# A change to a kernel

A Trainium2 kernel in Tile. Each change is traced through the code before it is run; then its result is given, and at the end why.

## The inputs

From the reference program:

~~~python
D_MODEL = 1024
BATCH = 1
SEQ = 256
DEPTH = 2
D_MIX = D_MODEL
M_HEADS = 4
M_HEAD_DIM = D_MIX // 16
M_WIDTH = M_HEADS * M_HEAD_DIM
M_CHUNK = 64
M_QK_CONV = 4
C_WIDTH = D_MIX // 4
C_KERNEL = 31
A_HEADS = 4
A_HEAD_DIM = D_MIX // 16
A_WIDTH = A_HEADS * 2 * A_HEAD_DIM
Q_BLOCK = 128
SPLIT_SIZES = (M_WIDTH, M_WIDTH, M_WIDTH, M_WIDTH, M_HEADS, M_HEADS,
               C_WIDTH, C_WIDTH, A_WIDTH, A_WIDTH, A_WIDTH)
D_IN = 4 * M_WIDTH + 2 * M_HEADS + 2 * C_WIDTH + 3 * A_WIDTH
FF_DENSE = ((8 * D_MODEL // 3 + 127) // 128) * 128
N_EXPERTS = 8
TOP_K = 2
FF_EXPERT = 7 * D_MODEL // 2
N_DENSE = (DEPTH + 1) // 2
N_MOE = DEPTH // 2
PLE_DIM = 256
EPS = 1e-6
kernel_name = "hybrid_mlstm_conformer_diffattn_moe_trunk"
~~~

The reference program's inputs, by name, type and shape:

~~~text
x: float32 [1, 256, 1024]
p: float32 [2, 1, 256, 256]
mix_norm_g: float32 [2, 1024]
w_in: float32 [2, 1024, 3080]
b_igate: float32 [2, 4]
b_fgate: float32 [2, 4]
m_qk_conv_w: float32 [2, 4, 512]
m_out_norm_g: float32 [2, 256]
c_conv_w: float32 [2, 31, 256]
c_conv_b: float32 [2, 256]
c_ln_g: float32 [2, 256]
c_ln_b: float32 [2, 256]
a_q_norm_g: float32 [2, 64]
a_k_norm_g: float32 [2, 64]
a_lambda_q1: float32 [2, 64]
a_lambda_k1: float32 [2, 64]
a_lambda_q2: float32 [2, 64]
a_lambda_k2: float32 [2, 64]
a_subln_g: float32 [2, 128]
w_out: float32 [2, 1024, 1024]
ffn_norm_g: float32 [2, 1024]
dense_w_gate: float32 [1, 1024, 2816]
dense_w_up: float32 [1, 1024, 2816]
dense_w_down: float32 [1, 2816, 1024]
router_w: float32 [1, 1024, 8]
moe_w_gate: float32 [1, 8, 1024, 3584]
moe_w_up: float32 [1, 8, 1024, 3584]
moe_w_down: float32 [1, 8, 3584, 1024]
ple_norm_g: float32 [2, 1024]
w_ple_gate: float32 [2, 1024, 1024]
w_ple_proj: float32 [2, 256, 1024]
~~~

## The kernel

This version passes the check below. Parts that the changes do not touch are left out, as marked.

~~~python
import math
from contextlib import ExitStack
import numpy as np
import concourse.bass as bass
import concourse.tile as tile
from concourse import mybir
from concourse._compat import with_exitstack
F32 = mybir.dt.float32
F32R = mybir.dt.float32r
I32 = mybir.dt.int32
U32 = mybir.dt.uint32
AF = mybir.ActivationFunctionType
ALU = mybir.AluOpType
AX = mybir.AxisListType
S = 256
D = 1024
KT = D // 128
DEPTH = 2
NE = 8
# ... lines 20 to 26 stand in the diff
TAPS = 31
QTAPS = 4
P_MIXG, P_FFNG, P_PLEG = 0, 8, 16
P_QKW = 24
P_MOG = 40
P_CW = 42
P_CB = 104
P_LNG = 106
P_LNB = 108
P_AQ, P_AK, P_SUB = 110, 111, 112
P_LQ, P_LK = 113, 115
P_BF, P_BI = 117, 118
NPAR = 119
C_ID = 0
C_TRI = 128
C_IOTA = 256
C_TWICE = 384
C_FOLD = 512
C_EXP = 576
C_PLACE = 584
NCON = 592
ROWS = (4, 5, 0, 1, 6, 7, 2, 3)
@with_exitstack
def tile_trunk(ctx, tc, x, par, con, abias, wif, rw, pt, w1, w2, wgu, wdn, wpg, wpp, wm, gb, out):
    nc = tc.nc
    PSUM = bass.MemoryType.PSUM
    NRAW, NB, NHL = 5, 4, 3
    cst = ctx.enter_context(tc.tile_pool(name="cst", bufs=1))
    nrm = ctx.enter_context(tc.tile_pool(name="nrm", bufs=4))
    rawp = ctx.enter_context(tc.tile_pool(name="rawp", bufs=NRAW))
    hlp = ctx.enter_context(tc.tile_pool(name="hlp", bufs=NHL))
    big = ctx.enter_context(tc.tile_pool(name="big", bufs=1))
    ps = ctx.enter_context(tc.tile_pool(name="ps", bufs=1, space=PSUM))
    ctx.enter_context(tc.manual_schedule())
    def tok(t):
        return slice(128 * t, 128 * t + 128)
    LAT, AHEAD = 0.2, 1.2
    class Stream:
        def __init__(self, gen=None, pen=0):
            self.gen, self.pen = gen, pen
            self.t, self.e = 0.0, None
            self.next, self.names, self.bank = None, (), False
    class Engine:
        def __init__(self, queue, cost):
            self.queue, self.cost, self.clk = queue, cost, 0.0
        def __getattr__(self, op):
            fn = getattr(self.queue, op)
            def call(*args, **kw):
                tick(self, self.cost(op, args, kw))
                return fn(*args, **kw)
# ... lines 77 to 86 left out
    def act_cost(op, a, kw):
        c = 0.2 + size(*a[:2]) / 1400
        if len(a) > 2 and a[2] not in (AF.Copy, AF.Square, AF.Abs) and a[2] != tables[0]:
# ... lines 90 to 101 left out
    FAR = 1e9
# ... lines 103 to 110 left out
    held = {}
# ... lines 112 to 120 left out
        held[id(p)] = p, b
# ... lines 122 to 124 left out
    def rel(p):
        freeb.append((now(), held.pop(id(p))[1]))
    def advance(s):
        before, cur[0] = cur[0], s
# ... lines 129 to 136 left out
        if s.next is None and s in sides:
            sides.remove(s)
    def side(*gens, pen=0):
        for g in gens:
            s = Stream(g, pen)
            s.t, s.e = main.t, main.e
            sides.append(s)
# ... lines 144 to 153 left out
            if ready[n] > s.t:
                s.t, s.e = ready[n], pool
        t = max(s.next.clk, s.t + lat(s, s.next))
        return max(t, freeb[0][0] + LAT) if s.bank else t
    def best():
        c = [(estimate(s), s.pen, i, s.next, lambda s=s: advance(s)) for i, s in enumerate(sides)]
        c += [(t, pen, -1, act, lambda fn=fn: feed.advance(fn)) for t, pen, fn in feed.due()]
        t, _, _, e, fn = min(c, key=lambda v: v[:3], default=(FAR,) * 5)
        return t, e, fn
    def slot(until=0.0):
        while True:
            t, e, fn = best()
            if t > max(pe.clk, until) + (0.05 if e is pe else AHEAD):
                return
            fn()
    def force():
        t, e, fn = best()
        assert t < FAR
        fn()
    def emitted(*names):
        while any(n not in ready for n in names):
            force()
    def wait(*names):
        emitted(*names)
        t = max(ready[n] for n in names)
        if t > main.t:
            main.t, main.e = t, pool
            slot(main.t)
    def banks(n, shape, name):
        while len(freeb) < n + 1:
            force()
        return [bank(shape, name) for _ in range(n)]
    def drain():
        while sides:
            force()
    h = cst.tile([128, 2, D], F32, name="h")
    conT = cst.tile([128, NCON], F32, name="conT")
    parT = cst.tile([128, DEPTH, NPAR], F32, name="parT")
    rwT = cst.tile([128, KT, NE], F32, name="rwT")
    nc.sync.dma_start(conT[:, 0:128], con[:, 0:128])
    for f in range(2):
        nc.sync.dma_start(h[:, 0, 512 * f:512 * f + 512], x[:, 0, 512 * f:512 * f + 512])
    nc.sync.dma_start(parT, par)
    ident = conT[:, C_ID:C_ID + 128]
    tri = conT[:, C_TRI:C_TRI + 128]
    iota = conT[:, C_IOTA:C_IOTA + 128]
    twice = conT[:, C_TWICE:C_TWICE + 128]
    fold = conT[:, C_FOLD:C_FOLD + 64]
    experts = conT[:, C_EXP:C_EXP + NE]
# ... lines 203 to 215 stand in the diff
        if i and not (f == 0 and e % 2 == 0):
            MOE += [("d",) + FE[i - 1]]
        if f == NF - 1 and e % 2:
            MOE += [("d", e, f)]
    seq = []
    for L in range(DEPTH):
        for c in [w1[L, c] for c in (0, 4, 1, 2, 5, 3)] + [w2[L, c] for c in range(2)]:
            seq += [c[0], c[1]]
        if L % 2 == 0:
            down = iter(range(11))
            for f in range(6):
                seq += [wgu[c, k] for c in ((2 * f - 1, 2 * f) if f else (0,)) for k in range(2)]
                for g in ([f - 1] if f else []) + ([5] if f == 5 else []):
                    seq += [wdn[next(down)] for _ in range(2 if g else 1)]
        else:
            first_moe = len(seq)
            for kind, e, f in MOE:
                seq += [(e, f, u, k) for u in ((0, 1) if kind == "gu" else (2,)) for k in range(2)]
            last_moe = len(seq) - 2
        seq += [wpp[L]] + [wpg[L, f, k] for f in range(2) for k in range(2)]
    class Feed:
        def __init__(self):
            self.loaded = self.splitc = self.splitq = 0
            self.raws, self.half, self.hl = {}, [], []
            self.free = {"p": [3.0] * NRAW, "b": []}
            self.his, self.los = [(0.0, hlp)] * NHL, [(0.0, hlp)] * NHL
            self.tiles = {}
            self.dma = 3.7
            self.hold = len(seq)
            self.keep = False
            self.wide = (first_moe + 2, last_moe)
            self.order = None
        def pump(self, upto=None):
            while self.loaded < (upto or (len(seq) if self.order else first_moe)):
                which = next((w for w in "pb" if self.free[w]), None)
                if which is None:
                    return
                src = seq[self.loaded]
                if isinstance(src, tuple):
                    src = wm[(self.order[src[0]],) + src[1:]]
                self.dma = max(self.dma, self.free[which].pop(0)) + 2.65
                raw = (rawp if which == "p" else F[which]).tile([128, 2048], F32, name="raw" + which, tag="raw" + which)
                step = 1024 if self.loaded in (0, 1, first_moe, first_moe + 1, last_moe, last_moe + 1) else 2048
                for c in range(0, 2048, step):
                    nc.sync.dma_start(raw[:, c:c + step], src[:, c:c + step])
                self.raws[self.loaded] = raw, which, [self.dma + 2.0 - 1.3 * (1 - q) * (step == 1024) for q in range(2)]
                self.loaded += 1
        def advance(self, fn):
            before, cur[0] = cur[0], Stream()
# ... lines 265 to 268 left out
        def due(self):
            r = []
            if self.splitc < min(self.loaded, self.hold) and (self.splitq or self.his):
                t = self.raws[self.splitc][2][1 if self.whole() else self.splitq]
                pen = -3.0 if len(self.hl) + len(self.half) < 3 else 0.5
                r.append((max(act.clk, t, 0.0 if self.splitq else self.his[0][0] + LAT), pen, self.high))
            if self.half and not self.keep and (self.half[0][4] or self.los):
                t = max(dve.clk, self.half[0][3] + LAT, 0.0 if self.half[0][4] else self.los[0][0] + LAT)
                r.append((t, -3.0 if len(self.hl) < 1 else 0.5, self.low))
            return r
        def high(self):
# ... lines 280 to 288 left out
            act.activation(hi, r, AF.Copy)
            last = n * q + n == 2048
            self.half.append((hi, r, which if last else None, now(), q, i))
# ... lines 292 to 295 left out
        def low(self):
# ... lines 297 to 305 left out
            self.hl.append((hi, lo, now(), self.tiles.pop(i)[2] if n * q + n == 2048 else None))
            if which:
                self.free[which].append(now())
                self.pump()
        def take(self):
# ... lines 311 to 313 left out
            self.ends.append(last)
# ... lines 315 to 319 left out
        def done(self):
            pool = self.ends.pop(0)
            if pool:
                self.his.append((pe.clk, pool))
                self.los.append((pe.clk, hlp))
    feed = Feed()
# ... lines 326 to 345 left out
    def sweep(nq, nt, step, tmajor=False, hook=None):
        if not tmajor:
            for q in range(nq):
                hl = feed.take()
                for t in range(nt):
                    step(t, q, hl)
                    if t == nt - 1:
                        feed.done()
                    slot()
        else:
            hl = []
            for t in range(nt):
                for q in range(nq):
                    if t == 0:
                        hl.append(feed.take())
                    step(t, q, hl[q])
                    if t == nt - 1:
                        feed.done()
# ... lines 364 to 366 left out
    def splits(*parts):
        yield act
        for dh, _, src, g in parts:
            act.activation(dh, src, AF.Copy, scale=1.0 if g is None else g)
# ... lines 371 to 376 left out
    class Norm:
        def __init__(self, gcol, th, tl):
            self.g = gcol
            if tl:
                self.hi = big.tile([128, KT, S], F32R, name="nh", tag=th)
                self.lo = big.tile([128, KT, S], F32R, name="nl", tag=tl)
            else:
                self.hi, self.lo = big.tile([128, KT, S], F32, name="nf", tag=th), None
            self.r = nrm.tile([128, 2], F32, name="nr", tag="nr", bufs=2)
        def run(self, t):
            def turn(k4):
                p = bank([128, 4, 128], "ntp")
                for k in range(4):
                    pe.transpose(p[:, k], h[:, t, 128 * (4 * k4 + k):128 * (4 * k4 + k) + 128], ident)
                return p
            pp = []
            for k4 in range(KT // 4):
                if self.lo is not None or not pp:
                    yield pe
                    pp.append(turn(k4))
                    if self.lo is None:
                        yield pe
                        pp.append(turn(k4 + 1))
# ... lines 400 to 402 left out
                if self.lo is None:
                    yield act
                    for k in range(4):
                        act.activation(self.hi[:, ks[k], tok(t)], p[:, k], AF.Copy, scale=self.g[:, ks[k]:ks[k] + 1])
# ... lines 407 to 426 left out
        def side(self, t, after=True):
# ... lines 428 to 445 left out
    def mix(L, X, nxt, wk, leave):
        P = parT[:, L]
# ... lines 448 to 454 left out
        feed.pump(1)
# ... lines 456 to 458 left out
        feed.pump()
# ... lines 460 to 463 left out
        zpad = wk.tile([128, 2, TAPS - 1 + S], F32, name="zpad", tag="zpad", bufs=1)
        nc.gpsimd.memset(zpad[:, :, 0:TAPS - 1], 0.0)
        qkpad = wk.tile([128, 4, QTAPS - 1 + S], F32, name="qkpad", tag="u")
        nc.gpsimd.memset(qkpad[:, :, 0:QTAPS - 1], 0.0)
        rowt = wk.tile([36, S], F32, name="rowt", tag="rowt", bufs=1)
# ... lines 469 to 471 left out
        Y, C = {}, {}
        zacc = wk.tile([128, 2, S], F32, name="z", tag="z", bufs=1)
        def post_z(t):
# ... lines 475 to 482 left out
            for g in range(2):
                pe.transpose(p[:, g], sg[:, 1, 128 * g:128 * g + 128], ident)
            yield act
            act.activation(zpad[:, :, TAPS - 1 + 128 * t:TAPS - 1 + 128 * t + 128], p, AF.Copy)
            rel(p)
            set_ready(*n_(("z", t)))
        def conv():
            yield wh(act, ("z", 0), ("z", 1))
            for j in range(TAPS):
                for g in range(2):
                    w = P[:, P_CW + TAPS * g + j:P_CW + TAPS * g + j + 1]
                    if j == 0:
                        act.activation(zacc[:, g], zpad[:, g, j:j + S], AF.Identity, scale=w,
                                       bias=P[:, P_CB + g:P_CB + g + 1])
                    else:
                        dve.scalar_tensor_tensor(zacc[:, g], zpad[:, g, j:j + S], w, zacc[:, g],
# ... lines 499 to 501 left out
        def conv_norm(t):
            yield wh(pe, "conv")
            p = bank([128, 256], "pzn")
            for g in range(2):
                pe.transpose(p[:, 128 * g:128 * g + 128], zacc[:, g, tok(t)], ident)
# ... lines 507 to 523 left out
            for g in range(2):
                pe.transpose(p[:, g], zn[:, 128 * g:128 * g + 128], ident)
# ... lines 526 to 533 left out
        qT = wk.tile([128, 4, S], F32, name="qT", tag="qT", bufs=1)
        kT = wk.tile([128, 4, S], F32, name="kT", tag="kT", bufs=1)
# ... lines 536 to 538 left out
        def lam():
# ... lines 540 to 545 left out
            pe.matmul(p, lhsT=ones[0:64, :], rhs=lp, start=True, stop=True)
# ... lines 547 to 553 left out
        def post_qk(c, t, dst, gc):
# ... lines 555 to 569 left out
            dve.tensor_tensor(qc, qc, r[:, :, None].to_broadcast([128, 8, 64]), op=ALU.mult)
            yield pe
            p = bank([128, 4, 128], "pqt")
            for hd in range(4):
                pe.transpose(p[:, hd], u[:, 128 * hd:128 * hd + 128], ident)
            yield act
            act.activation(dst[:, :, tok(t)], p, AF.Copy, scale=P[:, gc:gc + 1])
            rel(p)
            set_ready(*n_(("T", c, t)))
        def attn(hd):
# ... lines 580 to 614 left out
            for b in range(3):
                pe.transpose(p[:, b], ac[:, b], ident)
            yield act
            act.activation(ac, p, AF.Copy)
# ... lines 619 to 641 left out
            for b in range(2):
                act.activation(yn[:, b], ya[:, b], AF.Copy, scale=r[:, b:b + 1])
# ... lines 644 to 646 left out
            for b in range(2):
                pe.transpose(p[:, 1 - b], yn[:, b], ident)
# ... lines 649 to 651 left out
        qk = wk.tile([128, 4, S], F32, name="qk", tag="qk", bufs=1)
        so = wk.tile([128, 2, 256], F32, name="so", tag="so", bufs=1)
        mx = wk.tile([4, S], F32, name="mx", tag="mx", bufs=1)
        cT = nrm.tile([128, 2, 4], F32, name="cT", tag="cT", bufs=1)
        em = nrm.tile([128, 2, 4], F32, name="em", tag="em", bufs=1)
        def gates():
# ... lines 658 to 661 left out
            pif = bank([128, S], "pif")
# ... lines 663 to 667 left out
            for t in range(2):
                yield when(dve, (X, t, "r"))
                dg = nrm.tile([128, 128], F32, name="dg", tag="dg", bufs=1)
                dve.tensor_scalar(dg, ident, X.of(t), None, op0=ALU.mult)
                yield pe
                pe.matmul(prr[:36, t], lhsT=ones[:, 0:36], rhs=dg, start=True, stop=True)
            yield act
            gp = wk.tile([36, S], F32, name="gp", tag="gp", bufs=1)
            act.activation(gp, prr[:36].rearrange("p a b -> p (a b)"), AF.Copy)
# ... lines 677 to 681 left out
            ig = wk.tile([4, S], F32, name="ig", tag="ig", bufs=1)
            ab = wk.tile([4, S], F32, name="ab", tag="wifh", bufs=1)
            lf = wk.tile([4, S], F32, name="lf", tag="wifl", bufs=1)
            yield act
            act.activation(ab, gp[0:4], AF.Abs, bias=bf)
            act.activation(ig, gp[32:36], AF.Copy)
# ... lines 688 to 701 left out
            for t in range(2):
                pe.transpose(p[:, t, :36], rowt[:, tok(t)], ident[:36, :36])
            yield act
            act.activation(cT, p[:, :, 0:4], AF.Copy)
# ... lines 706 to 708 left out
        def post_mqk(t):
            yield wh(pe, ("C", 4, t))
            p = bank([128, 4, 128], "pmqt")
            for g in range(4):
                pe.transpose(p[:, g], C[4, t][:, 128 * g:128 * g + 128], ident)
            yield act
            act.activation(qkpad[:, :, QTAPS - 1 + 128 * t:QTAPS - 1 + 128 * t + 128], p, AF.Copy)
            rel(p)
            set_ready(*n_(("T", 4, t)))
        def qkconv():
            for g in (0, 2, 1, 3):
                yield wh(act, ("T", 4, 0), ("T", 4, 1))
                for j in range(QTAPS):
                    w = P[:, P_QKW + QTAPS * g + j:P_QKW + QTAPS * g + j + 1]
                    if j == 0:
                        act.activation(qk[:, g], qkpad[:, g, j:j + S], AF.Copy, scale=w)
                        yield dve
                    else:
                        dve.scalar_tensor_tensor(qk[:, g], qkpad[:, g, j:j + S], w, qk[:, g],
# ... lines 728 to 732 left out
        def weights(hd):
# ... lines 734 to 736 left out
            pb = bank([128, S], "pb")
            pe.matmul(pb, lhsT=ident[0:4, hd:hd + 1].to_broadcast([4, 128]), rhs=mx, start=True, stop=True)
# ... lines 739 to 756 left out
        def read(t):
# ... lines 758 to 785 left out
            dve.tensor_tensor(ym, nd[:, :, 0:64], r[:, :, None].to_broadcast([128, 4, 64]), op=ALU.mult)
# ... lines 787 to 790 left out
            for g in range(2):
                pe.transpose(p[:, g], ym[:, 2 * g:2 * g + 2].rearrange("p a b -> p (a b)"), ident)
# ... lines 793 to 796 left out
        def copies(c, pp, *after):
            yield wh(act, *after)
            for t in range(2):
                C[c, t] = wk.tile([128, 512], F32, name="cc", tag="sb", bufs=2)
                act.activation(C[c, t], pp[t], AF.Copy, scale=X.of(t))
# ... lines 802 to 805 left out
        def copy_mv(pp):
            for t in range(2):
                yield act
                act.activation(v1[:, t, :, 0:64], pp[t][:, 0:256].rearrange("p (n w) -> p n w", n=4), AF.Copy,
# ... lines 810 to 813 left out
        def copy_av(pp):
            for t in range(2):
                yield act
                act.activation(av[:, t], pp[t], AF.Copy, scale=X.of(t))
# ... lines 818 to 824 left out
        cols(pz, X.xf, tmajor=True, hook=lambda t: side(post_z(t), pen=-1))
        Y["h"] = big.tile([128, KT, S], F32R, name="yh", tag="xh")
        Y["l"] = big.tile([128, KT, S], F32R, name="yl", tag="xl")
# ... lines 828 to 856 left out
    def dense(L, X, nxt):
        wk = F["wk"]
        acc = banks(4, [128, 512], "pdn")
        acc = [acc[0:2], acc[2:4]]
        H, SL = {}, {}
        def gate(f, t, g, w, last):
# ... lines 863 to 867 left out
            set_ready(("S", f, t))
        def up(f, t, u, w, bk):
            yield when(dve, ("S", f, t))
# ... lines 871 to 875 left out
            for k in range(n):
                pe.transpose(p[:, k], sl[:, 128 * k:128 * k + 128], ident)
# ... lines 878 to 884 left out
            def g(k, t):
                wait(("H", f, t))
                return H[f, t][0][:, k], H[f, t][1][:, k]
            return g
        def first(t):
            side(gate(0, t, pp[t][:, 0:256], 256, None), up(0, t, pp[t][:, 256:512], 256, pp[t]))
        pp = banks(2, [128, 512], "pg")
        cols(pp, X.xf, tmajor=True, hook=first)
        for f in range(1, 6):
            pg = banks(2, [128, 512], "pg")
            cols(pg, X.xf)
            side(*[gate(f, t, pg[t], 512, pg[t]) for t in range(2)])
            pu = banks(2, [128, 512], "pu")
            cols(pu, X.xf)
            side(*[up(f, t, pu[t], 512, pu[t]) for t in range(2)])
            rows(acc, hf(f - 1), 2 if f == 1 else 4, f == 1, False)
        wait(("H", 5, 0), ("H", 5, 1))
        N = nxt()
        rows(acc, hf(5), 4, False, True, tmajor=True, hook=lambda t: add_norm(acc, t, N))
        return N
    def moe(L, X, nxt):
        g = X.g
        top = cst.tile([128, 2, 8], F32, name="top")
        idx = cst.tile([128, 2, 8], U32, name="idx")
        idf = cst.tile([128, 2, 2], F32, name="idf")
        oh = cst.tile([128, 2, 2, NE], F32, name="oh")
        gt = cst.tile([128, 2, 2], F32, name="gt")
        ex = cst.tile([128, 2, 2], F32, name="ex")
        comb = cst.tile([128, 2, NE], F32, name="comb")
        selm = cst.tile([128, 2, NE], F32, name="selm")
        rm = cst.tile([128, 2, NE], F32, name="rm")
        ah = big.tile([128, 2, D], F32R, name="rh", tag="ah")
        al = big.tile([128, 2, D], F32R, name="rl", tag="xh")
        hg = big.tile([128, 2, D], F32, name="hg", tag="xl")
        def normed(t):
            for f in range(2):
                s = slice(512 * f, 512 * f + 512)
                yield when(dve, (X, t, "turned"))
                dve.tensor_tensor(hg[:, t, s], h[:, t, s], F["gain"][f], op=ALU.mult)
                yield when(act, (X, t, "r"))
                act.activation(ah[:, t, s], hg[:, t, s], AF.Copy, scale=X.of(t))
                yield when(dve, *[("ranks", 1) if f else ("order",)] * t)
                dve.scalar_tensor_tensor(al[:, t, s], hg[:, t, s], X.of(t), ah[:, t, s].bitcast(F32),
                                         op0=ALU.mult, op1=ALU.subtract)
                set_ready(("normed", t, f))
        def choose(t):
            yield when(pe, (X, t, 0))
            pl = bank([128, NE], "prl")
            for k in range(KT):
# ... lines 934 to 940 stand in the diff
            dve.max_index(idx[:, t], top[:, t], pl)
            rel(pl)
            dve.tensor_copy(idf[:, t], idx[:, t, 0:2])
            dve.tensor_scalar(oh[:, t, 0], experts, idf[:, t, 0:1], None, op0=ALU.is_equal)
            dve.scalar_tensor_tensor(selm[:, t], experts, idf[:, t, 1:2], oh[:, t, 0], op0=ALU.is_equal, op1=ALU.add)
            set_ready(("chosen", t))
        def combine(t):
            yield when(dve, ("SL", 0, 0), (X, t, "r"))
            e, q, c = ex[:, t], gt[:, t], comb[:, t]
            dve.tensor_scalar(e[:, 0:1], top[:, t, 1:2], top[:, t, 0:1], X.of(t), op0=ALU.subtract, op1=ALU.mult)
            yield pool
            pool.tensor_tensor(e[:, 0:1], euler, e[:, 0:1], op=ALU.pow)
            yield dve
            dve.tensor_scalar(e[:, 1:2], e[:, 0:1], 1.0, None, op0=ALU.add)
            dve.reciprocal(q[:, 0:1], e[:, 1:2])
            dve.tensor_tensor(q[:, 1:2], q[:, 0:1], e[:, 0:1], op=ALU.mult)
            dve.tensor_tensor(oh[:, t, 1], selm[:, t], oh[:, t, 0], op=ALU.subtract)
            dve.tensor_scalar(c, oh[:, t, 0], q[:, 0:1], None, op0=ALU.mult)
# ... lines 959 to 969 stand in the diff
            pr = bank([128, 3, NE], "prk")
            for t in range(2):
                yield when(pe, ("chosen", t), ("logits", 1))
                if t:
                    for t2 in range(2):
# ... lines 975 to 981 stand in the diff
                              key[:, :, None].to_broadcast([128, NE, NE]), op=ALU.is_gt)
            dve.tensor_reduce(place, sq, axis=AX.X, op=ALU.add)
            dve.tensor_tensor(perm, place[:, None, :].to_broadcast([128, NE, NE]),
                              places[:, :, None].to_broadcast([128, NE, NE]), op=ALU.is_equal)
            dve.tensor_tensor(sq, perm, experts[:, None, :].to_broadcast([128, NE, NE]), op=ALU.mult)
            dve.tensor_reduce(key, sq, axis=AX.X, op=ALU.add)
            dve.tensor_copy(order, key)
            set_ready(("order",))
            dve.tensor_tensor(rm, pr[:, 0:2], selm, op=ALU.mult)
            for t in range(2):
                permuted(rp, rm, t)
                set_ready(("ranks", t))
            yield when(dve, ("SL", 0, 0))
            dve.tensor_scalar(slots, place, float(MANY), 64.0, op0=ALU.is_lt, op1=ALU.mult)
            dve.tensor_tensor(key, pr[:, 2], slots, op=ALU.subtract)
            rel(pr)
            dve.tensor_reduce(cnt, key, axis=AX.X, op=ALU.max)
            dve.tensor_copy(cni, cnt)
            set_ready(("count",))
        def permuted(to, v, t):
            dve.tensor_tensor(sq, perm, v[:, t, None, :].to_broadcast([128, NE, NE]), op=ALU.mult)
            dve.tensor_reduce(to[:, t], sq, axis=AX.X, op=ALU.add)
        cnt = cst.tile([128, 1], F32, name="cnt")
        cni = cst.tile([128, 1], I32, name="cni")
        order = cst.tile([128, NE], I32, name="order")
        key = cst.tile([128, NE], F32, name="key")
        place = cst.tile([128, NE], F32, name="place")
        slots = cst.tile([128, NE], F32, name="slots")
        sq = cst.tile([128, NE, NE], F32, name="sq")
        perm = cst.tile([128, NE, NE], F32, name="perm")
        rp = cst.tile([128, 2, NE], F32, name="rp")
        cp = cst.tile([128, 2, NE], F32, name="cp")
        feed.hold, feed.keep = feed.splitc, True
        side(choose(0), choose(1), ranks(), pen=-3)
        side(normed(0), normed(1), pen=-1)
        side(combine(0), combine(1), pen=-2)
        XP, PT, HT, SL, Y, YS, WS = {}, {}, {}, {}, {}, {}, {}
        def gather(j2):
            n, _, own, cs = columns(j2)
            P = F["P"].tile([128, 2, 320], F32R, name="P", tag="P", bufs=1)
            for t in range(2):
                yield when(dve, ("ranks", t))
                for j, c, d in cs:
                    e = 2 * j2 + j
                    dve.tensor_scalar(P[:, t, c:d], (iota if SLOTS[e] == 128 else twice)[:, :d - c], rp[:, t, e:e + 1], None,
                                      op0=ALU.is_equal)
            for i in range(2):
                x = big.tile([128, KT // 2, n], F32R, name="gx", tag=("al", "xl")[i])
                for k in range(KT // 2):
                    XP[j2, KT // 2 * i + k] = x[:, k]
            side(*[part(j2, P, k) for k in range(KT)], pen=-3)
            PE2 = [P[:, :, own[j]:own[j] + 128] for j in range(2)]
            side(*[turned(2 * j2 + j, PE2[j]) for j in range(2)], pen=1)
            side(weigh(j2, PE2), pen=1)
        def part(j2, P, k):
            yield when(pe, ("normed", 0, k // 4), ("normed", 1, k // 4))
            n, win, _, _ = columns(j2)
            p = bank([128, 2, n // 2], "pgx")
            for i, a in enumerate((ah, al)):
                for t in range(2):
                    pe.matmul(p[:, i], lhsT=a[:, t, 128 * k:128 * k + 128], rhs=P[:, t, win[i]:win[i] + n // 2],
                              start=t == 0, stop=t == 1)
            yield act
            x = XP[j2, k]
            if n == 384:
                act.activation(x, p.rearrange("p a b -> p (a b)"), AF.Copy)
            else:
                act.activation(x.rearrange("p (j a c) -> p a j c", j=2, a=2),
                               p.rearrange("p a (j c) -> p a j c", j=2), AF.Copy)
            rel(p)
            set_ready(("X", j2, k))
        def tokens(e, k):
            x = XP[e // 2, k]
            if SLOTS[e] == 128:
                return x[:, 0:128], x[:, 256:384]
            return x[:, 128:256] if SLOTS[e ^ 1] == 128 else x[:, 128 * (e % 2):128 * (e % 2) + 128]
        def columns(j2):
            m = [SLOTS[2 * j2 + j] == 128 for j in range(2)]
            if not any(m):
                return 256, (64, 64), (0, 128), [(0, 0, 128), (1, 128, 256)]
            a, b = (0, 1) if m[0] else (1, 0)
            return 384, (64, 0), (64, 192) if m[0] else (192, 64), [(b, 0, 64), (a, 64, 192), (b, 192, 320)]
        def weigh(j2, P):
            yield when(pe, ("comb", 0), ("comb", 1))
            p = bank([128, 2, NE], "pws")
            for j in range(2):
                for t in range(2):
                    pe.matmul(p[:, j], lhsT=P[j][:, t].bitcast(F32), rhs=cp[:, t], start=t == 0, stop=t == 1)
            yield act
            w = F["P"].tile([128, 2, NE], F32, name="ws", tag="ws")
            act.activation(w, p, AF.Copy)
            rel(p)
            for j in range(2):
                WS[2 * j2 + j] = w[:, j, 2 * j2 + j:2 * j2 + j + 1]
                set_ready(("W", 2 * j2 + j))
        def turned(e, P):
            yield when(pe, ("X", e // 2, KT - 1))
            p = bank([128, 2, 128], "ppt")
# ... lines 1080 to 1086 stand in the diff
        def back(e, f, n):
            i = FE.index((e, f)) - n
            return [("HT",) + FE[i]] if i >= 0 else []
        def gate(e, f, pg):
            yield when(act, *back(e, f, 2))
            sl = F["P"].tile([128, 512], F32, name="msl", tag="msl")
            if SLOTS[e] == 128:
                act.activation(sl, pg, AF.Silu)
                rel(pg)
            else:
                p = yield from folded(pg)
                yield act
                sl = sl[:, :256]
                act.activation(sl, p, AF.Silu)
                rel(p)
            SL[e, f] = sl
            set_ready(("SL", e, f))
        def folded(pg):
            sg = F["P"].tile([128, 512], F32, name="msg", tag="msg")
            act.activation(sg, pg, AF.Copy)
            rel(pg)
            yield pe
            p = bank([128, 256], "pht")
            for k in range(4):
                pe.matmul(p[:, 64 * k:64 * k + 64], lhsT=sg[:, 128 * k:128 * k + 128], rhs=fold, start=True, stop=True)
            return p
        def up(e, f, pu):
            many = SLOTS[e] == 128
            if many:
                yield when(dve, ("SL", e, f))
                p = pu
            else:
                yield act
                p = yield from folded(pu)
                yield when(dve, ("SL", e, f))
            sl = SL.pop((e, f))
            dve.tensor_tensor(sl, sl, p, op=ALU.mult)
            rel(p)
            T = F["T"].tile([128, 4, 2, 128], F32R, name="mt", tag="mt")
            if many:
                yield pe
                p = bank([128, 4, 128], "pht")
                for k in range(4):
                    pe.transpose(p[:, k], sl[:, 128 * k:128 * k + 128], ident)
                yield from splits((T[:, :, 0], T[:, :, 1], p, None))
                rel(p)
            else:
                yield from splits((T[:, :, 0, 0:64], T[:, :, 0, 64:128], sl.rearrange("p (a b) -> p a b", a=4), None))
            HT[e, f] = T
            set_ready(("HT", e, f))
        def overflow():
            def part(src):
                r = F["P"].tile([128, 512], F32, name="or", tag="my", bufs=4)
                nc.sync.dma_start(r, src)
                return r
            cm = F["P"].tile([128, 2, NE, NF], F32, name="cm", tag="P", bufs=1)
            cn = F["P"].tile([128, 2, NE * NF], F32, name="cn", tag="msg")
            dve.tensor_tensor(rm, rm, slots[:, None, :].to_broadcast([128, 2, NE]), op=ALU.subtract)
            dve.scalar_tensor_tensor(rm, rm, 64.0, comb, op0=ALU.is_gt, op1=ALU.mult)
            for f in range(NF):
# ... lines 1147 to 1149 left out
            with tc.For_i(0, NE * NF, 1) as i:
                xf = []
                for t in range(2):
                    x = F["T"].tile([128, KT, 128], F32, name="oxf", tag="mt")
                    xf.append(x)
                    for k4 in range(2):
                        p = bank([128, 4, 128], "ogx")
                        for k in range(4):
                            s = slice(512 * k4 + 128 * k, 512 * k4 + 128 * k + 128)
                            pe.matmul(p[:, k], lhsT=ah[:, t, s].bitcast(F32), rhs=ident, start=True, stop=False)
                            pe.matmul(p[:, k], lhsT=al[:, t, s].bitcast(F32), rhs=ident, start=False, stop=True)
                        act.activation(x[:, 4 * k4:4 * k4 + 4], p, AF.Copy)
                        rel(p)
                pp = []
                for u in range(2):
                    pp.append([bank([128, 512], "ogu") for _ in range(2)])
# ... lines 1166 to 1170 left out
                for t in range(2):
                    sl = F["P"].tile([128, 512], F32, name="osl", tag="msl")
                    act.activation(sl, pp[0][t], AF.Silu)
                    dve.tensor_tensor(sl, sl, pp[1][t], op=ALU.mult)
                    rel(pp[0][t])
                    rel(pp[1][t])
                    p = bank([128, 4, 128], "oht")
                    for k in range(4):
                        pe.transpose(p[:, k], sl[:, 128 * k:128 * k + 128], ident)
                    hT.append(F["P"].tile([128, 4, 128], F32, name="ohs", tag="my", bufs=4))
                    act.activation(hT[t], p, AF.Copy)
                    rel(p)
                for n in range(2):
                    py = [bank([128, 512], "ody") for _ in range(2)]
                    for k in range(4):
                        c = 1024 * (k % 2) + 512 * n
                        r = part(w[i, 2, k // 2, :, c:c + 512])
                        for t in range(2):
                            pe.matmul(py[t], lhsT=hT[t][:, k], rhs=r, start=k == 0, stop=k == 3)
                    s = slice(512 * n, 512 * n + 512)
                    for t in range(2):
                        dve.scalar_tensor_tensor(h[:, t, s], py[t], cm[:, t, 0:1], h[:, t, s],
                                                 op0=ALU.mult, op1=ALU.add)
                        rel(py[t])
                dve.tensor_copy(cn, cm)
                dve.tensor_copy(cm[:, :, :NE * NF - 1], cn[:, :, 1:])
        def product(e, outs, lhs, hl, start, stop):
            hi, lo = (v.rearrange("p (k n c) -> p k n c", n=len(outs), c=512) for v in hl)
            for k, x in enumerate(lhs):
                first, last = start and not k, stop and k == len(lhs) - 1
                if SLOTS[e] == 128:
                    mm3(outs, *x, [(hi[:, k, n], lo[:, k, n]) for n in range(len(outs))], first, last)
                else:
                    for n, o in enumerate(outs):
                        pe.matmul(o, lhsT=x, rhs=hi[:, k, n], start=first, stop=False)
                        pe.matmul(o, lhsT=x, rhs=lo[:, k, n], start=False, stop=last)
            feed.done()
            slot()
        def gate_up(e, f):
            pp = []
            for u, fn in enumerate((gate, up)):
                p, = banks(1, [128, 512], ("pmg", "pmu")[u])
                k = 0
                while k < KT:
                    hl = feed.take()
                    n = hl[0].shape[1] // 512
                    for i in range(k, k + n):
                        wait(("X", e // 2, i))
                    product(e, [p], [tokens(e, i) for i in range(k, k + n)], hl, k == 0, k + n == KT)
                    k += n
# ... lines 1221 to 1233 stand in the diff
        def down(e, f):
            if f == 0:
                Y[e] = banks(2, [128, 512], "pmy")
            wait(("HT", e, f))
            T = HT.pop((e, f))
            k = 0
            while k < 4:
                hl = feed.take()
                n = hl[0].shape[1] // 1024
                x = [(T[:, i, 0], T[:, i, 1]) if SLOTS[e] == 128 else T[:, i, 0] for i in range(k, k + n)]
                product(e, Y[e], x, hl, f == k == 0, f == NF - 1 and k + n == 4)
                k += n
        def read_out(e):
            yield when(act, ("W", e), *[("SC", d, t) for d in range(e) if not (together(e) and d == e ^ 1)
                                        for t in range(2)])
            YS[e] = []
            for n in range(2):
                y = F["P"].tile([128, 512], F32, name="my", tag="my", bufs=4)
                YS[e].append(y)
                act.activation(y, Y[e][n], AF.Copy, scale=WS[e])
                rel(Y[e][n])
            set_ready(("Y", e))
        def together(e):
            return e < NE - 2 and SLOTS[e] != SLOTS[e ^ 1]
        def scatter(es, t, N=None):
            for n in range(2):
                yield when(pe, *[(a, e) for a in ("Y", "PT") for e in es])
                s = slice(512 * n, 512 * n + 512)
                p = bank([128, 512], "psc")
                for e in es:
                    pe.matmul(p, lhsT=PT[e][:, t].bitcast(F32), rhs=YS[e][n], start=e == es[0], stop=e == es[-1])
                yield dve
                dve.tensor_tensor(h[:, t, s], h[:, t, s], p, op=ALU.add)
                rel(p)
            for e in es:
                set_ready(("SC", e, t))
            if N:
                N.side(t)
        emitted(("order",))
        feed.order = nc.values_load_multi_w_load_instructions(
# ... lines 1274 to 1285 stand in the diff
                gate_up(e, f)
                if f == NF - 1 and e % 2 and e + 1 < NE:
                    side(gather(e // 2 + 1))
                if (e, f) == (NE - 1, 0):
                    emitted(("PT", e - 1), ("PT", e))
                    F["E"] = embedding(L, F["P"].tile([128, 2, S], F32, name="emb", tag="P", bufs=1),
                                       big.tile([128, 2, 2, S], F32R, name="embh", tag="ah"))
            else:
                if (e, f) == FE[-1]:
                    feed.hold = last_moe + 2
                    N = nxt()
                down(e, f)
                if f == NF - 1:
                    es = [e]
                    if together(e):
                        es = [e - 1, e] if e % 2 else []
                    side(read_out(e), *[scatter(es, t, N) for t in range(2 if es else 0)], pen=-4 if N else 0)
        emitted(("Y", NE - 1))
        feed.hold = len(seq)
        emitted(*[("SC", NE - 1, t) for t in range(2)])
        return N
    def embedding(L, ptf, halves, *after):
        ph, pl = halves[:, 0], halves[:, 1]
        nc.gpsimd.dma_start(ptf, pt[:, L])
        def go():
            yield when(act, *after)
            yield from splits((ph, pl, ptf, None))
            set_ready(("p", L))
        side(go(), pen=3)
        return ph, pl
    def ple(L, X, nxt, wk):
        ph, pl = F["E"]
        wait(("p", L))
        acc = banks(4, [128, 512], "ppp")
        acc = [acc[0:2], acc[2:4]]
        rows(acc, lambda k, t: (ph[:, k, tok(t)], pl[:, k, tok(t)]), 2, True, True)
        N = nxt() if nxt else None
        def gate(f, t, pg):
            yield when(act, (X, t, "r"), *[("G", L, f - 1, t)] * (f > 0))
            sg = wk.tile([128, 512], F32, name="psg", tag="msl" if L % 2 else "sl", bufs=2 if L % 2 else 4)
            n = 2 if nxt is None and f and t else 1
            cs = [slice(512 // n * i, 512 // n * (i + 1)) for i in range(n)]
            for c in cs:
                act.activation(sg[:, c], pg[:, c], AF.Sigmoid, scale=X.of(t))
            yield dve
            for c in cs:
                s = slice(512 * f + c.start, 512 * f + c.stop)
                dve.tensor_tensor(sg[:, c], sg[:, c], acc[t][f][:, c], op=ALU.mult)
                dve.tensor_tensor(h[:, t, s], h[:, t, s], sg[:, c], op=ALU.add)
                if nxt is None:
# ... lines 1336 to 1344 left out
        emitted(*[("G", L, f, t) for f in range(2) for t in range(2)])
# ... lines 1346 to 1353 left out
    X = norm_of(0)()
    for t in range(2):
        main.t = (2.5, 10.0)[t]
        X.side(t, after=False)
    main.t = 2.5
    pools, F = ExitStack(), {}
    def ffn_pools(n):
        pools.close()
        L = n // 3
        if L % 2:
            F["T"] = pools.enter_context(tc.tile_pool(name="hidden", bufs=2))
            F["b"] = pools.enter_context(tc.tile_pool(name="rawb", bufs=NB))
            feed.his.append((main.t, pools.enter_context(tc.tile_pool(name="hlm", bufs=1))))
            F["P"] = pools.enter_context(tc.tile_pool(name="slots", bufs=2))
            F["gain"] = [F["P"].tile([128, 512], F32, name="gain", tag="my", bufs=4) for f in range(2)]
            for f in range(2):
                nc.gpsimd.dma_start(F["gain"][f], gb[:, 512 * f:512 * f + 512])
            feed.free["b"] = [main.t] * NB
            feed.pump()
        else:
            F["wk"] = pools.enter_context(tc.tile_pool(name=f"wk{n}", bufs=2))
            F["E"] = embedding(L, F["wk"].tile([128, 2, S], F32, name="emb", tag="emb", bufs=1),
                               F["wk"].tile([128, 2, 2, S], F32R, name="embh", tag="embh", bufs=1), ("H", 0, 1))
    for n in range(3 * DEPTH):
        L, c = divmod(n, 3)
        if c == 0:
            wk = pools.enter_context(tc.tile_pool(name=f"wk{n}", bufs=2))
# ... lines 1381 to 1383 left out
        else:
            X = ple(L, X, norm_of(n + 1), F["P" if L % 2 else "wk"])
            pools.close()
    pools.close()
def _constants():
    con = np.zeros((128, NCON), np.float32)
    con[:, C_ID:C_ID + 128] = np.eye(128)
    con[:, C_TRI:C_TRI + 128] = np.triu(np.ones((128, 128)))
# ... lines 1392 to 1395 left out
    con[:, C_PLACE:C_PLACE + NE] = np.array(PLACES)[None, :]
# ... lines 1397 to 1418 left out
def _pack(i):
# ... lines 1420 to 1426 left out
    for L in range(DEPTH):
        P = par[:, L]
# ... lines 1429 to 1466 left out
    wm = np.empty((NE, NF, 3, 2, 128, 2048), np.float32)
    for e in range(NE):
        wm[e, :, 0] = _halves(_cols(i["moe_w_gate"][0, e]))
        wm[e, :, 1] = _halves(_cols(i["moe_w_up"][0, e]))
        wm[e, :, 2] = i["moe_w_down"][0, e].reshape(NF, 2, 2, 128, 1024).transpose(0, 1, 3, 2, 4).reshape(NF, 2, 128, 2048)
    return dict(
        x=i["x"][0].reshape(2, 128, D).transpose(1, 0, 2), par=par, con=_constants(), abias=_alibi(), wif=wif,
        rw=i["router_w"][0].reshape(KT, 128, NE).transpose(1, 0, 2),
        pt=i["p"][:, 0].transpose(0, 2, 1).reshape(DEPTH, 2, 128, S).transpose(2, 0, 1, 3),
        w1=_halves(w1), w2=_halves(w2), wgu=_halves(wgu), wdn=wdn, wpg=wpg, wpp=wpp, wm=wm, gb=np.tile(i["ffn_norm_g"][1], (128, 1)))
def kernel(**inputs):
# ... lines 1478 to 1481 left out
    for name, a in _pack(inputs).items():
        a = np.ascontiguousarray(a)
        arrays[f"in_{name}"] = a
        args.append(nc.dram_tensor(f"in_{name}", a.shape, mybir.dt.from_np(a.dtype), kind="ExternalInput").ap())
    args.append(nc.dram_tensor("out_0", (128, 2, D), F32, kind="ExternalOutput").ap())
# ... lines 1487 to 1490 left out
    return np.ascontiguousarray(got.transpose(1, 0, 2)).reshape(1, S, D)
~~~

## The check

Each version is built for the chip and then run in the instruction-level simulator with its race detector on. The run must end, and the outputs must be finite and agree with the reference within bounds. A version can fail by a data race, a semaphore race, a deadlock, NaN or inf, wrong values, a read of memory that it has not written, or a refusal by the build. The simulator fills memory that was never written with NaN and refuses most reads of bytes that still belong to an earlier tile. Tile gives a tile its slot at its first write; tiles of one tag take their slots in the order in which the code first writes them, while other ready work may be reordered; a deadlock over slots is found when the kernel is built.

## Change 1, to the kernel above

~~~diff
--- before.py
+++ after.py
@@ -20,7 +20,7 @@
 FFD = 2816
 FFE = 3584
 NF = FFE // 512
-PLACES = (0, 3, 1, 4, 2, 5, 6, 7)
+PLACES = (0, 3, 4, 1, 5, 6, 2, 7)
 MANY = 3
 SLOTS = tuple(128 if v < MANY else 64 for v in PLACES)
 EPS = 1e-6
@@ -203,13 +203,11 @@
     places = conT[:, C_PLACE:C_PLACE + NE]
     ones = cst.tile([128, 128], F32, name="ones")
     nc.gpsimd.memset(ones, 1.0)
-    spare = cst.tile([128, 256], F32R, name="spare")
-    nc.scalar.activation(spare, ones[:, 0:1].to_broadcast([128, 256]), AF.Copy)
     euler = cst.tile([128, 1], F32, name="euler")
     nc.gpsimd.memset(euler, math.e)
     mhalf = cst.tile([128, 8], F32, name="mhalf")
     nc.gpsimd.memset(mhalf, -0.5)
-    FE = [(2 * j + e, f) for j in range(NE // 2) for f in range(NF) for e in range(2)]
+    FE = [(e, f) for e in range(NE) for f in range(NF)]
     MOE = []
     for i, (e, f) in enumerate(FE):
         MOE += [("gu", e, f)]
@@ -934,7 +932,7 @@
                 if k == KT // 2:
                     yield when(pe, (X, t, 1), (X, 1, "turned"))
                 pe.matmul(pl, lhsT=X.hi[:, k, tok(t)], rhs=rwT[:, k], start=k == 0, stop=k == KT - 1)
-            busy((12, 10)[t])
+            busy(t)
             set_ready(("logits", t))
             yield dve
             dve.max(top[:, t], pl)
@@ -959,11 +957,10 @@
             dve.scalar_tensor_tensor(c, oh[:, t, 1], q[:, 1:2], c, op0=ALU.mult, op1=ALU.add)
             permuted(cp, comb, t)
             set_ready(("comb", t))
-        def busy(n):
+        def busy(t):
             p = bank([128, 512], "busy")
             c, cur[0] = cur[0], None
-            for _ in range(n):
-                pe.matmul(p[:, 0:256], lhsT=spare[:, 0:128], rhs=spare, start=True, stop=True)
+            pe.matmul(p, lhsT=ident, rhs=h[:, t, 0:512], start=True, stop=True)
             cur[0] = c
             rel(p)
         def ranks():
@@ -975,7 +972,7 @@
                         pe.matmul(pr[:, 2], lhsT=ones, rhs=selm[:, t2], start=t2 == 0, stop=t2 == 1)
                     pe.matmul(pr[:, 1], lhsT=ones, rhs=selm[:, 0], start=True, stop=False)
                 pe.matmul(pr[:, t], lhsT=tri, rhs=selm[:, t], start=t == 0, stop=True)
-                busy((4, 24)[t])
+                busy(t)
             yield dve
             dve.scalar_tensor_tensor(key, pr[:, 2], 8.0, experts, op0=ALU.mult, op1=ALU.subtract)
             dve.tensor_tensor(sq, key[:, None, :].to_broadcast([128, NE, NE]),
@@ -1080,7 +1077,7 @@
             for t in range(2):
                 pe.transpose(p[:, t], P[:, t].bitcast(F32), ident)
             yield act
-            PT[e] = F["P"].tile([128, 2, 128], F32R, name="PT", tag="PT", bufs=4)
+            PT[e] = F["P"].tile([128, 2, 128], F32R, name="PT", tag="PT", bufs=3)
             act.activation(PT[e], p, AF.Copy)
             rel(p)
             set_ready(("PT", e))
@@ -1221,13 +1218,10 @@
                 pp.append(p)
                 if (e, f) != (2, 0):
                     side(fn(e, f, p), pen=-4 if f == NF - 1 else -1)
-            if (e, f) == (1, 0):
-                emitted(("count",))
-                more.append(nc.values_load(cni[0:1, 0:1], min_val=0, max_val=S))
             if (e, f) == (2, 0):
                 emitted(("PT", 2), ("PT", 3), ("SC", 1, 0), ("SC", 1, 1))
                 cur[0] = None
-                with tc.If(more[0] > 64):
+                with tc.If(nc.values_load(cni[0:1, 0:1], min_val=0, max_val=S) > 64):
                     overflow()
                 cur[0] = main
                 side(gate(e, f, pp[0]), up(e, f, pp[1]), pen=-1)
@@ -1274,12 +1268,9 @@
             order[0:1], engines=(mybir.EngineType.SP,), min_val=0, max_val=NE - 1,
             skip_runtime_bounds_check_because="each is a sum of one of the numbers 0 to 7 and of zeros")[1]
         feed.pump()
-        more = []
         side(gather(0), pen=-3)
-        emitted(("X", 0, 3))
-        feed.hold, feed.keep = first_moe + 1, False
         emitted(("X", 0, 7))
-        feed.hold = len(seq)
+        feed.hold, feed.keep = len(seq), False
         N = None
         for kind, e, f in MOE:
             if kind == "gu":
~~~

### Trace

1. The diff, hunk by hunk.
 - `PLACES` becomes (0,3,4,1,5,6,2,7). With `MANY = 3`, `SLOTS` goes from (128,64,128,64,128,64,64,64) to (128,64,64,128,64,64,128,64).
 - `spare` (1 KiB) and its activation go. `FE` goes from pair-interleaved to expert by expert.
 - `busy` takes `t` and issues one fp32 matmul of `ident` by `h[:, t, 0:512]`. Its calls in `choose` and `ranks` change.
 - Tag `PT` goes from 4 slots to 3.
 - The load of `cni` moves from (1,0) to (2,0), and its `emitted(("count",))` goes.
 - `feed.hold` and `feed.keep` are lifted only after `("X", 0, 7)`. `more` goes.

2. Does the new `PLACES` break the columns? Pair 1 is (64,128): a=1, b=0, own=(192,64), cs = [(0,0,64),(1,64,192),(0,192,320)]. P[0]=192:320 and P[1]=64:192 are each expert's own columns. The high window 64:256 gives 128 columns of a and 64 of b; the low window 0:192 gives 64 of b and then a. In the 384 columns, `x[:, 0:128], x[:, 256:384]` are a's high and low, and `x[:, 128:256]` is b's high and low. Pair 2 is (64,64): window 64:192 holds expert 4's repeat and expert 5's first 64, and the rearrange gives (j a c). Pair 3 is (128,64), the form of pair 0. All 320 columns of P fit, and `_constants` places `PLACES` in the constant. This closes.

3. Is MOE complete? Start: gu(0,0), gu(0,1), d(0,0), gu(0,2), d(0,1). Middle: gu(1,0), i=7, adds d(0,6). End of pair 0: gu(1,6), d(1,5), d(1,6); then gu(2,0) with no d. Last: gu(7,6), d(7,5), d(7,6). Each gu and d occurs once, and a d follows its gu. `seq` is made from the same MOE. `back` looks two entries back in FE, whose d comes earlier in MOE, so two `mt` tiles suffice. At most one Y pair is accumulating at a time, fewer banks than before.

4. `busy(t)`: `ident` and `h` are both F32, 128 by 128 against 128 by 512, into one 2 KiB bank, start and stop true. `h` is written before the MoE layer begins. PE reads SBUF legally, nobody reads the result, and `rel(p)` lets the bank be reused under tracked dependencies. Its neighbours on PE write `pl` and `pr`, other tiles. `spare` has no remaining reader.

5. Moved load of `cni`: is `dve.tensor_copy(cni, cnt)` traced before `nc.values_load(cni...)`? It follows `("SL", 0, 0)` in `ranks()`, pen=-3. SL(0,0) is written by the first gate, and the load stands thirteen later gu steps on. `emitted(..., ("SC", 1, 0), ...)` does not name `count`, but SC needs W, which needs `("comb", t)`, itself behind the same SL. The count work is DVE work ready since the first unit. No credible schedule leaves it for later.

6. Hold until X(0,7): does anything before it need the feed? `part` needs `normed`; `normed(1)` needs `order` and `("ranks", 1)`; `ranks` sets these before its `yield when(dve, ("SL", 0, 0))`. `gather(0)` needs only `ranks`. No link goes to the feed, so there is no cycle.

7. read_out and scatter. `together` is true for e=0..3 and false for 4..7. Experts 0 and 1 therefore share a scatter, made after d(1,6): `es = [e - 1, e]`. Experts 2 and 3 share one after d(3,6). Experts 4, 5, 6 and 7 scatter singly. `read_out(5)` waits on SC 0..4, so four `my` slots suffice. N is set only at FE[-1], so d(6,6) passes None. That is consistent.

8. PT with three slots. First writes are `act.activation(PT[e], p, AF.Copy)` for e=0,1,2,3. PT[0], PT[1] and PT[2] fill the slots; PT[3] needs the slot of PT[0]. The last readers of PT[0] are the `pe.matmul(p, lhsT=PT[e][:, t]...` of scatter([0,1], 1), n=1. Is PT[3]'s write issued after them?

9. No line orders it so. `gather(1)` is made by `side(gather(e // 2 + 1))` right after gate_up(1,6), before down(1,5) and down(1,6). The scatter is made only after down(1,6). `turned(3)` waits for `("X", 1, 7)` alone. `emitted(("PT", 2), ("PT", 3), ("SC", 1, 0), ("SC", 1, 1))` demands all four but gives no order among them.

10. What does the time model choose? `best` sorts by time first, then pen. By `self.dma ... + 2.65`, two downs are four raw tiles, about 10.6 us. In that time ACT has four high halves of about 1.66 us (6.6), eight parts of 384 columns at 0.47 (3.8) and about 1.9 for gate and up of (1,6), or 12.3 us in all. ACT is thus near full, and pen=1 puts `turned` last on ties. X(1,7) is ready near the end of down(1,6), or shortly after, since gate_up(2,0) waits for it.

11. A correction to the thought that this delay might save it. The scatter needs read_out(1), then four turns of PE fp32 matmuls, each of two 512-column products, with `yield dve` and a bank between turns. PT[3] needs only two small transposes and one 256-column copy. During the scatter's waits on DVE, `turned(3)` has an earlier estimate on PE and then on ACT. So PT[3]'s copy is likely issued before the last read of PT[0], and perhaps before read_out(1) itself. Lines of `advance`, `estimate` and `bank` are left out, so this is likely, not certain.

12. Consequence if so. ACT runs in the written order here, since the kernel is traced under `tc.manual_schedule()`. The copy into PT[3] waits for PE's scatter. If read_out(1) stands behind it on ACT, scatter waits for `YS[1]`, which waits for that copy: a cycle. If read_out(1) is ahead, PE still has gate_up(2,0) products among the scatter turns, and these need high halves that ACT makes after the blocked copy, which is again a cycle. With four slots PT[3] has a slot of its own and none of this arises.

13. Pair 1 to 2 repeats the pattern. PT[5] takes the slot of PT[2], whose last reader is scatter([2,3], 1), made after d(3,6), while gather(2) starts after gu(3,6). For pair 3, PT[7] takes PT[4]'s slot, and SC(4) comes long before. That one closes.

14. The If: `cm` takes tag `P`, bufs=1, so `weigh(1)` must be traced first. It is a sibling of `turned` with comb long ready, and SC(1) takes several turns, so it is likely done. Overflow's `my`, `mt`, `msl` and `msg` tiles follow SC(1) and the last work of (1,6). SBUF use shrinks by 1 KiB for `spare` and 1 KiB for `PT`.

15. Weighing. Columns, the unit order, `busy`, the count load and the hold all close. The open fault is the third PT slot: two experts scattered together keep PT[0] alive while PT[3] is wanted, and nothing orders the two. It happens twice. The forecast is a slot deadlock at build, with some chance that the time model orders every write late enough.

Verdict before the run: it deadlocks (chance of passing: 42 in 100).

### Result

The version deadlocked.

~~~text
DeadlockException: Deadlock detected!
Tile PT_6047 (needed by I-6048, InstActivation from kernel.py::76) is waiting for a slot of tag 'PT' (without tag= or offset=, a tile's tag is its name) of pool 'slots' (bufs=3); all of that tag's slots are held by PT_4417, PT_4438, PT_6045.
Tile rawb_6067 (needed by I-6068, InstDMACopy from kernel.py::258) is waiting for a slot of tag 'rawb' (without tag= or offset=, a tile's tag is its name) of pool 'rawb' (bufs=4); all of that tag's slots are held by rawb_5853, rawb_5870, rawb_5886, rawb_5907.
If the tiles on a line above must be live at the same time, raise bufs= for their tag or give some of them another tag.
  line 1478, in kernel: with tile.TileContext(nc) as tc:
~~~

## Trying a fix

Steps 8 to 12 found it. `PT_6047` fits PT[3]; the held `PT_4417`, `PT_4438` and `PT_6045` fit PT[0], PT[1] and PT[2], under `bufs=3`. The `rawb` line likely follows from the blocked copy. A fourth slot serves pairs 1 and 2 alike, without delaying `turned`.

~~~diff
--- before.py
+++ after.py
@@ -1078,5 +1078,5 @@
                 pe.transpose(p[:, t], P[:, t].bitcast(F32), ident)
             yield act
-            PT[e] = F["P"].tile([128, 2, 128], F32R, name="PT", tag="PT", bufs=3)
+            PT[e] = F["P"].tile([128, 2, 128], F32R, name="PT", tag="PT", bufs=4)
             act.activation(PT[e], p, AF.Copy)
             rel(p)
~~~

Four slots hold two pairs at once. PT[4] and PT[5] reuse the slots of PT[0] and PT[1], whose scatters end before `overflow`, and PT[6] and PT[7] follow `scatter` of experts 2 and 3. The extra 1 KiB fits, since the passing kernel had it and `spare` besides. Left as risks are the `cni` load without its `emitted`, and `weigh(1)` against the tile `cm`, whose order rests on left-out lines. Both look early enough, so a pass is expected. Chance of passing: 87 in 100.

The patched version passed the check.

The pass confirms that a fourth slot cures the fault for this check. The run does not show which work stood behind the copy, and the patched version was not run on a chip. The patch adds no order; it gives up the 1 KiB saved on `PT` and keeps every other hunk, none of them tested alone. That the `rawb` load follows from the blocked copy is a guess at left-out lines, and the try says "likely".

## Why change 1 failed

The deciding rule, that a tile waits until a slot of its tag is free, comes from the message. Two experts awaiting a joint scatter and the next two make four live tiles. Before the change `bufs=4` protected these lines: the expert that now waits had a slot of its own, so its copy needed no order against the scatter.

On a chip. The build stops while the instructions are being ordered, so no program exists and nothing reaches a chip.

The trace in hindsight. Steps 8 and 9 decided it, and the message fits them.

Step 5 is false in "thirteen later gu steps on": from `(0, 0)` to `(2, 0)` it is 7 + 7 = 14.

Steps 10 to 12 rest on left-out lines of the time model. The result supports their likely order, but not which of the two cycles in step 12 closed. The patched version keeps every other change, so it settles the doubts of steps 2 to 7 and 14 for this check. The repeat in step 13, `PT[5]` on the slot of `PT[2]`, was not reached if the stuck tile is expert 3's, as is likely (not run on its own); with four slots that pairing is gone.

To carry over. When a tag's `bufs` is lowered, count the tiles still awaiting their last reader when the next group is first written. Where a joint consumer such as this `scatter` keeps two alive, look for a line that orders it before the write that reuses their slot.
